# A change to a kernel

A Trainium2 kernel in raw Bass. Each change is traced through the code before it is run; then its result is given, and at the end why.

## The inputs

From the reference program:

~~~python
D_MODEL = 1024
BATCH = 1
SEQ = 1024
DEPTH = 1
DEC_BATCH = 8
DEC_SEQ = 16
PAST_LEN = 1024
CHUNK = 64
HEAD_DIM = 64
WINDOW = 128
WIN_CHUNKS = WINDOW // CHUNK
WIN_ROWS = WIN_CHUNKS * CHUNK
BAND = (WIN_CHUNKS + 1) * CHUNK
A_HEADS = 8
A_KV_HEADS = 2
A_GROUP = A_HEADS // A_KV_HEADS
A_WIDTH = A_HEADS * HEAD_DIM
A_KV_COLS = A_KV_HEADS * HEAD_DIM
B_HEADS = 4
B_V_DIM = 2 * HEAD_DIM
B_WIDTH = B_HEADS * B_V_DIM
B_QK_COLS = B_HEADS * 2 * HEAD_DIM
MIX_WIDTH = A_WIDTH + B_WIDTH
PLE_DIM = 256
Q_BLOCK = 128
NORM_EPS = 1e-6
SUBLN_EPS = 1e-5
NEG_INF = -1e30
IN_SIZES = (A_WIDTH, A_KV_COLS, A_KV_COLS, A_WIDTH, B_QK_COLS, B_QK_COLS, B_WIDTH, B_WIDTH)
IN_COLS = sum(IN_SIZES)
SPLIT_AT = tuple(int(c) for c in np.cumsum(IN_SIZES)[:-1])
kernel_name = 'hymba_swa_sink_diffattn_alibi_streaming_step'
_drawn_inputs = setup_inputs
def setup_inputs(seed: int = 0) -> dict:
    key = jax.random.key(seed)
    ks = jax.random.split(key, 24)
    f = jnp.float32
    n = lambda k, shape, s=1.0: (jax.random.normal(k, shape, f) * s).astype(f)
    return {
        'x_prompt': n(ks[0], (BATCH, SEQ, D_MODEL)),
        'x_sample': n(ks[1], (DEC_BATCH, DEC_SEQ, D_MODEL)),
        'cache_a_k': n(ks[2], (DEPTH, DEC_BATCH, WIN_ROWS, A_KV_HEADS, HEAD_DIM)),
        'cache_a_v': n(ks[3], (DEPTH, DEC_BATCH, WIN_ROWS, A_KV_HEADS, HEAD_DIM)),
        'cache_b_k': n(ks[4], (DEPTH, DEC_BATCH, PAST_LEN, B_HEADS, 2 * HEAD_DIM)),
        'cache_b_v': n(ks[5], (DEPTH, DEC_BATCH, PAST_LEN, B_HEADS, B_V_DIM)),
        'p_prompt': n(ks[6], (DEPTH, BATCH, SEQ, PLE_DIM)),
        'p_sample': n(ks[7], (DEPTH, DEC_BATCH, DEC_SEQ, PLE_DIM)),
        'pre_norm_g': 1.0 + n(ks[8], (DEPTH, D_MODEL), 0.05),
        'post_norm_g': 1.0 + n(ks[9], (DEPTH, D_MODEL), 0.05),
        'w_in': n(ks[10], (DEPTH, D_MODEL, IN_COLS), D_MODEL ** -0.5),
        'a_sinks': n(ks[11], (DEPTH, A_HEADS), 0.5),
        'b_lambda_q1': n(ks[12], (DEPTH, HEAD_DIM), 0.1),
        'b_lambda_k1': n(ks[13], (DEPTH, HEAD_DIM), 0.1),
        'b_lambda_q2': n(ks[14], (DEPTH, HEAD_DIM), 0.1),
        'b_lambda_k2': n(ks[15], (DEPTH, HEAD_DIM), 0.1),
        'b_subln_g': 1.0 + n(ks[16], (DEPTH, B_V_DIM), 0.05),
        'w_out': n(ks[17], (DEPTH, MIX_WIDTH, D_MODEL), MIX_WIDTH ** -0.5),
        'w_gate': n(ks[18], (DEPTH, D_MODEL, D_MODEL), D_MODEL ** -0.5),
        'w_ple': n(ks[19], (DEPTH, PLE_DIM, D_MODEL), PLE_DIM ** -0.5),
        'ple_norm_g': 1.0 + n(ks[20], (DEPTH, D_MODEL), 0.05),
    }
def setup_inputs(seed=0):
    import zlib
    import numpy as np
    out = dict(_drawn_inputs(seed))
    spreads = {}
    factors = {'a_sinks': 5.123, 'b_lambda_q2': 8.0, 'ple_norm_g': 3.191}
    for name, (base, spread) in spreads.items():
        noise = np.random.default_rng([zlib.crc32(name.encode()), seed]).standard_normal(out[name].shape)
        drawn = base * np.exp(spread * noise) if base else spread * noise
        out[name] = __import__('jax').numpy.asarray(drawn.astype(out[name].dtype))
    for name, factor in factors.items():
        out[name] = (out[name] * factor).astype(out[name].dtype)
    return out
~~~

## The kernel

This version passes the check below. Parts that the changes do not touch are left out, as marked.

~~~python
from contextlib import ExitStack
import numpy as np
import concourse.bass as bass
from concourse import mybir
F32 = mybir.dt.float32
F32R = mybir.dt.float32r
ALU = mybir.AluOpType
ACT = mybir.ActivationFunctionType
AX_X = mybir.AxisListType.X
P = 128
D = 1024
KT = D // P
SEQ = 1024
NT = SEQ // P
DEC = 8
DSEQ = 16
TOK = SEQ + DEC * DSEQ
TT = TOK // P
NCH = 3
RUN = TOK // NCH
PAST = 1024
CHUNK = 64
# ... lines 23 to 25 left out
HD = 64
AG = 4
BH = 4
# ... lines 29 to 35 left out
HIGHEST = 3e38
SCALE = HD ** -0.5
NZ = 8
NKV = 5
NQ = 8
NB_IN = 2 * NKV + NQ
G_IN = NB_IN // 2
def wait(eng, sem, value):
    if not isinstance(value, int) or value > 0:
        eng.wait_ge(sem, value)
def pipeline(eng, lags, pieces, period):
    most, end = max(lags), pieces[-1][0]
    def tick(group, newest, piece=None):
        for i, lag in enumerate(lags):
# ... lines 50 to 58 left out
    for last, steps in pieces:
# ... lines 60 to 73 left out
    pipeline(eng, [lag for lag, _ in steps], [(last, [step for _, step in steps])], period)
def encoder_step(nc, xT, pT, w_in, w_out, w_gate, w_ple, gains, lam_in, sinks, tables,
# ... lines 76 to 78 left out
    with ExitStack() as whole:
        qo = whole.enter_context(nc.sbuf_tensor("qo", [P, 8, TOK], F32))
# ... lines 81 to 85 left out
        w_slot = [whole.enter_context(nc.sbuf_tensor(name, [P, KT, P], dtype))
                  for name, dtype in (("w_raw", F32), ("w_hi", F32R), ("w_lo", F32R))]
        early = whole.enter_context(nc.sbuf_tensor("strip_then_z", [P, SEQ], F32))
        with ExitStack() as attention:
            at = nc.sbuf_base
            plane = attention.enter_context(nc.sbuf_tensor("plane", [P, 2 * KT * TOK], F32))
            split = nc.alloc_sbuf_tensor_at("split", [P, 2 * KT * TOK], F32R, offset=at)
            kT = plane[:, 0:5 * TOK].rearrange("p (b t) -> p b t", b=5)
            v_tok = plane[:, 5 * TOK:10 * TOK].rearrange("p (t c) -> p t c", t=TT)
            upper = plane[:, 10 * TOK:]
            x_raw, _ = gate_operands(plane)
            x_lo, x_hi = gate_operands(split)
            diff_q = DiffQ(nc, attention, early, lam_in, tables)
# ... lines 99 to 110 left out
def gate_operands(plane):
    def tiles(first):
# ... lines 113 to 118 left out
    for newest in range(last * period + max(lag for lag, _ in steps)):
        for lag, step in steps:
# ... lines 121 to 123 left out
class Maker:
    def __init__(self, nc, ctx, phase):
        self.nc, self.ctx, self.phase = nc, ctx, phase
    def sb(self, name, shape, dtype=F32):
        return self.ctx.enter_context(self.nc.sbuf_tensor(f"{self.phase}_{name}", shape, dtype))
    def ps(self, name, shape):
        return self.ctx.enter_context(self.nc.psum_tensor(f"{self.phase}_{name}", shape, F32))
    def sem(self, name):
        return self.ctx.enter_context(self.nc.semaphore(f"{self.phase}_{name}"))
class Warm:
    def __init__(self, nc, ctx):
        self.tile = ctx.enter_context(nc.sbuf_tensor("warm", [P, P], mybir.dt.bfloat16))
        self.cleared = ctx.enter_context(nc.semaphore("warm_cleared"))
# ... lines 137 to 139 left out
        for _ in range(times):
            pe.matmul(bank.rearrange("p (n c) -> p n c", c=P), self.tile[:],
                      self.tile[:, None, :].to_broadcast([P, 512 // P, P]), start=True, stop=True)
class Rsqrt:
    STEPS = 5
    def __init__(self, mk, name, rows, cols, width, eps, places=None):
        if places is None:
            places = [mk.sb(f"{name}_{what}", [rows, cols])[:] for what in ("mean", "root", "guess", "rstd")]
        self.v, self.s, self.y, self.out = places
        self.by_dve = mk.sem(name + "_dve")
        self.by_act = mk.sem(name + "_act")
        self.width, self.eps = width, eps
    def mean(self, dve, total):
        dve.tensor_scalar(self.v, total, 1.0 / self.width, self.eps, ALU.mult, ALU.add).then_inc(self.by_dve, 1)
    def scalar(self, act, before=0):
        act.wait_ge(self.by_dve, self.STEPS * before + 1)
        act.activation(self.s, self.v, ACT.Sqrt).then_inc(self.by_act, 1)
    def invert(self, dve, before=0):
        done = self.STEPS * before
        dve.wait_ge(self.by_act, before + 1)
        dve.reciprocal(self.y, self.s).then_inc(self.by_dve, 1)
        dve.wait_ge(self.by_dve, done + 2)
        dve.scalar_tensor_tensor(out=self.s, in0=self.y, scalar=-0.5, in1=self.y,
                                 op0=ALU.mult, op1=ALU.mult).then_inc(self.by_dve, 1)
        dve.wait_ge(self.by_dve, done + 3)
        dve.tensor_tensor(self.v, self.s, self.v, ALU.mult).then_inc(self.by_dve, 1)
        dve.wait_ge(self.by_dve, done + 4)
        dve.scalar_tensor_tensor(out=self.out, in0=self.v, scalar=1.5, in1=self.y,
                                 op0=ALU.add, op1=ALU.mult).then_inc(self.by_dve, 1)
        dve.wait_ge(self.by_dve, done + 5)
    def vector(self, dve, total, before=0):
        self.mean(dve, total)
        self.invert(dve, before)
def three_passes(pe, out, w_hi, w_lo, x_hi, x_lo, start, stop):
    pe.matmul(out, w_hi, x_hi, start=start, stop=False)
    pe.matmul(out, w_hi, x_lo, start=False, stop=False)
    return pe.matmul(out, w_lo, x_hi, start=False, stop=stop)
# ... lines 177 to 182 stand in the diff
    return x.rearrange("p (n c) -> p n c", n=NCH)
def project(nc, xT, w_in, gains, tables, h_dram, vnew_dram, kT_out, vT_out,
            ka_cache, va_cache, rolled_k, rolled_v, qo, kT, v_tok, upper, consts, gain, w_slot, diff_q):
# ... lines 186 to 191 stand in the diff
        rms = upper[:, 4 * TOK:5 * TOK]
        w_raw = [w_slot[0][:], upper[:, 5 * TOK:5 * TOK + KT * P].rearrange("p (k c) -> p k c", k=KT)]
        w_hi = [w_slot[1], mk.sb("w_hi1", [P, KT, P], F32R)]
# ... lines 195 to 198 left out
        x_raw = qo
        acc = [mk.ps(f"acc{s}", [P, NCH, 512]) for s in range(2)]
# ... lines 201 to 205 left out
        w_in_sem = [mk.sem(f"w_in{s}") for s in range(2)]
        v_stored, others_stored = mk.sem("v_stored"), mk.sem("others_stored")
        x_hi_done, x_lo_done = mk.sem("x_hi_done"), mk.sem("x_lo_done")
        squared, added, first_scaled = mk.sem("squared"), mk.sem("added"), mk.sem("first_scaled")
        w_hi_done, w_lo_done = mk.sem("w_hi_done"), mk.sem("w_lo_done")
        product = mk.sem("product")
# ... lines 212 to 221 stand in the diff
            return j + 2
        warm = Warm(nc, ctx)
        block = ctx.enter_context(nc.Block())
        @block.sync
        def _(sp):
            for n in range(NCH):
                sp.dma_start(run(x_raw[:, 0, :], n), run(xT[:, 0, :], n)).then_inc(x_first[n], 16)
            for k in range(1, KT):
                if k == KT // 2:
                    sp.dma_start(w_raw[1], w_in[NZ + 1]).then_inc(w_in_sem[1], 16)
                sp.dma_start(x_raw[:, k, :], xT[:, k, :]).then_inc(x_in[k], 16)
            sp.dma_start(consts[:], tables["consts"]).then_inc(consts_in, 16)
            diff_q.load(sp)
# ... lines 235 to 241 stand in the diff
                    sp.dma_start(h_dram[k], x_raw[:, k, :]).then_inc(h_stored, 16)
            sp.dma_start(rolled_k, ka_cache[:, :, DSEQ:WIN]).then_inc(others_stored, 16)
            sp.dma_start(rolled_v, va_cache[:, DSEQ:WIN, :]).then_inc(others_stored, 16)
            sp.wait_ge(v_copied, NKV * 3)
            sp.dma_start(vnew_dram, v_tok[:, TT - 1, :]).then_inc(others_stored, 16)
            sp.wait_ge(others_stored, 16 * (NKV + 3))
            sp.wait_ge(v_stored, 16 * NKV)
            sp.wait_ge(h_stored, 16 * KT)
        @block.scalar
        def _(act):
            def high(j):
                act.wait_ge(w_in_sem[j % 2], 16 * (j // 2 + 1))
                wait(act, product, j - 1)
                act.activation(w_hi[j % 2][:], w_raw[j % 2], ACT.Copy).then_inc(w_hi_done, 1)
# ... lines 256 to 258 left out
            def x_high(k):
                act.wait_ge(x_in[k], 16)
                act.activation(x_hi[:, k, :], x_raw[:, k, :], ACT.Copy,
                               scale=g_pre[:, k:k + 1]).then_inc(x_hi_done, 1)
# ... lines 263 to 273 left out
            for n in range(NCH):
                act.wait_ge(x_first[n], 16)
                act.activation(run(x_hi[:, 0, :], n), run(x_raw[:, 0, :], n), ACT.Copy,
                               scale=g_pre[:, 0:1]).then_inc(x_hi_done, 1)
# ... lines 278 to 290 left out
            for j in range(2, NB_IN):
# ... lines 292 to 295 left out
                if j == 3:
                    act.wait_ge(first_scaled, 1)
                    act.dma_start(kT_out[0], kT[:, 0, :]).then_inc(others_stored, 16)
# ... lines 299 to 302 left out
                if 2 <= j - 2 < 2 * NKV:
                    g, r = divmod(j - 2, 2)
                    if r == 0:
                        act.wait_ge(evacuated, j - 1)
                        act.dma_start(kT_out[g], kT[:, g, :]).then_inc(others_stored, 16)
                    else:
# ... lines 309 to 314 stand in the diff
            for j in range(2, NB_IN):
                pool.wait_ge(w_hi_done, splits(j))
                pool.wait_ge(product, j - 1)
                pool.tensor_tensor(w_lo[j % 2][:], w_raw[j % 2], w_hi[j % 2][:].bitcast(F32),
                                   ALU.subtract).then_inc(w_lo_done, 1)
            pool.wait_ge(w_lo_done, splits(NB_IN - 1))
        @block.tensor
        def _(pe):
# ... lines 323 to 352 left out
            def spread_squares():
                pe.wait_ge(added, KT)
                pe.wait_ge(consts_in, 16)
                for n in range(NCH):
# ... lines 357 to 363 stand in the diff
                    return
                pe.wait_ge(w_lo_done, splits(2 * g + r))
                pe.wait_ge(evacuated, 2 * g + r - 1)
                for k in range(KT):
                    if isinstance(g, int) and g == 1 and r == 0:
                        if k == NORM_AT:
                            spread_squares()
                    if isinstance(g, int) and g == 1:
# ... lines 372 to 374 left out
                            turn(0, 1)
                        elif r == 1 and k == FIRST_TURN_AT + 1:
# ... lines 377 to 386 stand in the diff
                wait(pe, v_copied, 3 * g + (0, -1, 1)[j])
                for t in range(n):
# ... lines 389 to 391 left out
            def turn_v(g, r):
                if r == 0 or isinstance(g, int) and g == 0:
                    return
                pe.wait_ge(evacuated, 2 * g + 2)
                for j in range(2):
# ... lines 397 to 403 stand in the diff
                dve.wait_ge(w_hi_done, done)
                dve.tensor_tensor(w_lo[r][:, rows, :], w_raw[r][:, rows, :], w_hi[r][:, rows, :].bitcast(F32),
                                  ALU.subtract).then_inc(w_lo_done, 1)
            def x_low(part, k, done):
                dve.wait_ge(x_hi_done, done)
                dve.scalar_tensor_tensor(out=part(x_lo[:, k, :]), in0=part(x_raw[:, k, :]), scalar=g_pre[:, k:k + 1],
                                         in1=part(x_hi[:, k, :]).bitcast(F32), op0=ALU.mult,
# ... lines 411 to 448 left out
            dve.tensor_tensor(kT[:, 0, :], kT[:, 0, :], rms, ALU.mult).then_inc(first_scaled, 1)
            dve.tensor_tensor(tmp[1], first_v, rms, ALU.mult).then_inc(first_scaled, 1)
            for j in range(2, 2 * NKV):
# ... lines 452 to 455 left out
                if r == 0:
                    to = kT[:, g, :]
                else:
                    wait(dve, v_turned, 3 * g)
                    wait(dve, v_stored, 16 * g)
                    to = tmp[1]
                dve.tensor_tensor(by_runs(to), acc_runs(r), by_runs(rms), ALU.mult).then_inc(evacuated, 1)
                k = j - 2
                dve.wait_ge(added, KT)
# ... lines 465 to 471 stand in the diff
                                         in1=by_runs(rms), op0=ALU.mult, op1=ALU.mult).then_inc(evacuated, 1)
            dve.wait_ge(evacuated, NB_IN)
class Band:
    def __init__(self, nc, ctx, sinks, tables):
        mk = Maker(nc, ctx, "band")
        self.band = mk.sb("table", [P, AG, BAND])
        self.sink_of = mk.sb("sink_of", [P, 2, AG + 1])
        self.arrived = mk.sem("arrived")
        self.sinks, self.tables = sinks, tables
    def load(self, sp):
        for m in range(2):
            for odd in range(2):
                rows, source = slice(odd * CHUNK, (odd + 1) * CHUNK), slice(m * CHUNK, (m + 1) * CHUNK)
                sp.dma_start(self.band[rows, 2 * m:2 * m + 2, :],
                             self.tables["band"][source, odd:AG:2, :]).then_inc(self.arrived, 16)
                sp.dma_start(self.sink_of[rows, m, :], self.sinks[source, :]).then_inc(self.arrived, 16)
class Ahead:
    UNITS = 5
    PER_ITEM = 4
    def __init__(self, nc, ctx, x_raw, neg_lam, sinks, tables, kb_cache, vb_cache,
                 ka_cache, va_cache, vnew_dram, h_dram, w_in, w_slot):
        mk = Maker(nc, ctx, "ahead")
        self.ring = mk.sb("ring", [P, self.UNITS * BH * 512])
# ... lines 495 to 508 left out
        self.neg_lam, self.tables, self.sinks = neg_lam, tables, sinks
        self.caches = kb_cache, ka_cache, vb_cache, va_cache, vnew_dram
        self.x_raw, self.h_dram, self.w_in, self.w_slot = x_raw, h_dram, w_in, w_slot
# ... lines 512 to 520 left out
    def load_unit(self, sp, u):
        item, part = divmod(u, self.PER_ITEM)
# ... lines 523 to 556 left out
def neg_lambda(mk, lam_in):
# ... lines 558 to 563 left out
    def vector(dve):
        dve.wait_ge(arrived, 16)
        dve.tensor_tensor(vec[:, 0:4:2, :], vec[:, 0:4:2, :], vec[:, 1:4:2, :], ALU.mult).then_inc(by_dve, 1)
# ... lines 567 to 569 left out
        dve.tensor_scalar(exps[:, 0:1], exps[:, 0:1], LAMBDA_INIT, None, ALU.add).then_inc(by_dve, 1)
# ... lines 571 to 573 left out
    def scalar(act):
        act.wait_ge(by_dve, 2)
        act.activation(exps[:], dots[:], ACT.Exp).then_inc(by_act, 1)
    return out, load, vector, scalar
class DiffQ:
    def __init__(self, nc, ctx, strip, lam_in, tables):
        mk = Maker(nc, ctx, "diff_q")
# ... lines 581 to 589 stand in the diff
        self.slot_b = [mk.sb(f"slot_b{p}", [P, P]) for p in range(2)]
        self.slot_a = [mk.sb(f"slot_a{p}", [P, P]) for p in range(2)]
        self.zeroed, self.ready, self.qo = mk.sem("zeroed"), mk.sem("ready"), qo
# ... lines 593 to 597 left out
    def place(self, pool, item, r):
        tokens = slice(SEQ + item * DSEQ, SEQ + (item + 1) * DSEQ)
        for m in range(2):
            rows = slice(m * HD, (m + 1) * HD)
            pool.tensor_copy(self.slot_b[r][rows, :].rearrange("p (h m t) -> p h m t", h=BH, m=2)[:, :, m],
                             self.qo[rows, BH:2 * BH, tokens]).then_inc(self.ready, 1)
            pool.tensor_copy(self.slot_a[r][rows, m * HD:(m + 1) * HD].rearrange("p (g t) -> p g t", g=AG),
                             self.qo[rows, 0:AG, tokens]).then_inc(self.ready, 1)
# ... lines 606 to 651 stand in the diff
        block = ctx.enter_context(nc.Block())
        @block.sync
        def _(sp):
# ... lines 655 to 658 left out
        def _(pool):
            ahead.zero_own(pool)
            ahead.keep_new_keys(pool, kT)
            ahead.split_first(pool)
# ... lines 663 to 675 stand in the diff
                    count = banks_before[i] + b
                    wait(pe, block_out, count - 1)
                    for j in range(n):
                        k = 4 * b + j
                        last = pe.transpose(blocks[:, count % 2, j * P:(j + 1) * P],
                                            prob[i % 4][:, 0, k * P:(k + 1) * P], ident)
                    last.then_inc(block_ready, 1)
            def average(i, h, t):
                pe.wait_ge(block_out, banks_before[i + 1])
                wait(pe, o_done, i - 1)
# ... lines 686 to 688 left out
                last.then_inc(av_done, 1)
            sequence([(0, scores), (3, turn), (4, average)])
        @block.vector
        def _(dve):
# ... lines 693 to 736 stand in the diff
                wait(act, av_done, i - 1)
                for b, n in banks(t):
                    count = banks_before[i] + b
                    act.wait_ge(block_ready, count + 1)
                    act.activation(turned[i % 2][:, 4 * b:4 * b + n, :],
# ... lines 742 to 757 stand in the diff
                               scale=inv[i % 8][:, 0:1]).then_inc(o_done, 1)
            sequence([(3, clear), (4, take), (0, exponent)])
            act.wait_ge(o_done, LAST)
# ... lines 761 to 766 stand in the diff
        nsink = mk.sb("nsink", [P, AG])
        slot = [spare[:, HALF * p:HALF * (p + 1)] for p in range(2)]
# ... lines 769 to 778 stand in the diff
        waited = mk.sb("waited", [P, 1])
        squares, other = (spare[:, 2 * HALF + 4 * P * i:2 * HALF + 4 * P * (i + 1)].rearrange("p (i c) -> p i c", c=P)
                           for i in range(2))
        normed = [other, squares]
        ssq = mk.sb("ssq", [P, BH * NT])
        sub = Rsqrt(mk, "sub", P, BH * NT, P, SUB_EPS)
        gain_sub = mk.sb("gain_sub", [P, 1])
        score = mk.ps("score", [P, 2, 512])
# ... lines 787 to 789 left out
        padded, nsink_done, scored = mk.sem("padded"), mk.sem("nsink_done"), mk.sem("scored")
        biased, max_ready, over_done = mk.sem("biased"), mk.sem("max_ready"), mk.sem("over_done")
        exp_done, den_done, inv_done = mk.sem("exp_done"), mk.sem("den_done"), mk.sem("inv_done")
        q_ready, scaled = mk.sem("q_ready"), mk.sem("scaled")
        block_ready, out_act, out_dve = mk.sem("block_ready"), mk.sem("out_act"), mk.sem("out_dve")
        av_done, o_out = mk.sem("av_done"), mk.sem("o_out")
# ... lines 796 to 805 left out
        def _(sp):
# ... lines 807 to 815 left out
        def _(pool):
# ... lines 817 to 825 left out
            def scale(g, r):
# ... lines 827 to 829 left out
                part = prob[item % 4][:, :, col:col + n]
# ... lines 831 to 839 left out
        def _(pe):
            def scores(g, r):
                item = 2 * g + r
                _, n = seen(g, r)
                first = (item + 1) * CHUNK - n
                pe.wait_ge(q_ready, item + 1)
                wait(pe, biased, AG * item)
                for j in range(2):
                    for m in range(2):
                        rows = slice(m * HD, (m + 1) * HD)
                        last = pe.matmul(score[:, m, j * 256:j * 256 + n],
                                         slot[r][rows, j * P:(j + 1) * P],
                                         kT[rows, 0, first:first + n], start=True, stop=True)
                last.then_inc(scored, 1)
# ... lines 854 to 862 left out
            def average(g, r):
# ... lines 864 to 867 left out
                for b in halves(g):
                    for m in range(2):
                        rows = slice(m * HD, (m + 1) * HD)
# ... lines 871 to 885 left out
        def _(dve):
            dve.wait_ge(band.arrived, 128)
            dve.wait_ge(padded, 4)
            for odd in range(2):
                rows = slice(odd * CHUNK, (odd + 1) * CHUNK)
# ... lines 891 to 894 left out
            def bias(g, r):
                item = 2 * g + r
                col, n = seen(g, r)
                dve.wait_ge(scored, item + 1)
                wait(dve, block_ready, item - 3)
                dve.memset(waited[:], 0.0)
                for s in range(AG):
                    dve.tensor_tensor_reduce(prob[item % 4][:, s, col:col + n],
                                             score[:, s // 2, (s % 2) * 256:(s % 2) * 256 + n],
                                             bias_tab[:, s, BAND - n:BAND], 1.0, HIGHEST, ALU.add, ALU.min,
                                             top[item % 4][:, s:s + 1]).then_inc(biased, 1)
                dve.wait_ge(biased, AG * (item + 1))
                dve.tensor_tensor(nmax[item % 4][:], top[item % 4][:], nsink[:], ALU.min).then_inc(max_ready, 1)
                dve.wait_ge(max_ready, item + 1)
                dve.tensor_tensor(over[item % 4][:], nmax[item % 4][:], nsink[:], ALU.subtract).then_inc(over_done, 1)
# ... lines 910 to 945 left out
            def exponent(g, r):
                item = 2 * g + r
                col, n = seen(g, r)
                act.wait_ge(over_done, item + 1)
                for s in range(AG):
                    act.activation(prob[item % 4][:, s, col:col + n], prob[item % 4][:, s, col:col + n], ACT.Exp, scale=-1.0,
                                   bias=nmax[item % 4][:, s:s + 1], accum_out=norm[item % 4][:, s:s + 1]).then_inc(exp_done, 1)
                act.activation(sink_e[item % 4][:], over[item % 4][:], ACT.Exp).then_inc(exp_done, 1)
# ... lines 954 to 988 left out
def gates_and_sample(nc, ahead, sample_q, x_raw, x_hi, x_lo, w_in, w_out, w_slot, z_sample, qo, ident):
    ROW = 2 * DSEQ
# ... lines 991 to 996 left out
        mk = Maker(nc, ctx, "smp")
        ka, va, own, new_keys = ahead.ka, ahead.va, ahead.own, ahead.new_keys
        w_raw = w_slot[0]
# ... lines 1000 to 1006 left out
        prob = mk.sb("prob", [P, PAST + 2 * P])
        turned = mk.sb("turned", [P, NB_KEYS + 2, P])
        waited = mk.sb("waited", [P, 1])
        o_b, o_a = mk.sb("o_b", [P, P]), mk.sb("o_a", [P, P])
        top, nmax, over = mk.sb("top", [P, 1]), mk.sb("nmax", [P, 2]), mk.sb("over", [P, 1])
        norm = mk.sb("norm", [P, 3])
        den = mk.sb("den", [P, 2])
        inv = [mk.sb(f"inv{p}", [P, 2]) for p in range(2)]
        coef = [mk.sb(f"coef{p}", [P, 1]) for p in range(2)]
        score = mk.ps("score", [P, 3, 512])
        blocks = mk.ps("blocks", [P, 2, 512])
        mixed = mk.ps("mixed", [P, 512])
        acc = mk.ps("acc", [P, 2, 512])
# ... lines 1020 to 1026 left out
        scored = mk.sem("scored")
        biased, max_ready, over_done = mk.sem("biased"), mk.sem("max_ready"), mk.sem("over_done")
        exp_done, den_done, inv_done = mk.sem("exp_done"), mk.sem("den_done"), mk.sem("inv_done")
        coef_done, block_ready = mk.sem("coef_done"), mk.sem("block_ready")
        out_act, out_dve = mk.sem("out_act"), mk.sem("out_dve")
        av_done, o_done, posted = mk.sem("av_done"), mk.sem("o_done"), mk.sem("posted")
# ... lines 1033 to 1104 left out
            def scores(i):
                r = i % 2
                own_tokens = slice(i * DSEQ, (i + 1) * DSEQ)
                pe.wait_ge(q_ready, PLACES * (i + 1))
                wait(pe, biased, 2 * i)
                for c in range(2):
                    ahead.wait_unit(pe, ahead.PER_ITEM * i + c)
                    keys = ahead.unit(ahead.PER_ITEM * i + c)
                    for h in range(BH):
                        rows = slice(h * ROW, (h + 1) * ROW)
                        last = pe.matmul(score[rows, c, :], slot_b[r][:, rows], keys[:, h, :], start=True, stop=True)
                    last.then_inc(k_used, 1)
                if i == 0:
                    pe.wait_ge(ahead.kept, 3)
                for h in range(BH):
                    rows = slice(h * ROW, (h + 1) * ROW)
                    pe.matmul(score[rows, 2, 0:DSEQ], slot_b[r][:, rows], new_keys[:, h + 1, own_tokens],
                              start=True, stop=True)
                pe.matmul(score_a[:, 0:DSEQ], slot_a[r][:], new_keys[:, 0, own_tokens], start=True, stop=True)
                pe.wait_ge(ahead.small_in[r], 64 * (i // 2 + 1))
                pe.matmul(score_a[:, DSEQ:DSEQ + WIN], slot_a[r][:], ka[r][:],
                          start=True, stop=True).then_inc(scored, 1)
# ... lines 1127 to 1191 left out
            def multiply(u):
                dve.wait_ge(sigmoid, u + 1)
                dve.tensor_tensor(swish[u % 2][:], acc[:, u % 2, 0:RUN], swish[u % 2][:], ALU.mult).then_inc(multiplied, 1)
            def bias(i):
                dve.wait_ge(scored, i + 1)
                wait(dve, exp_done, 3 * i)
                wait(dve, block_ready, 3 * i)
                dve.memset(waited[:], 0.0)
                dve.tensor_tensor_reduce(prob[:, 0:PAST + DSEQ], score_b, ahead.bias_b[:], 1.0, HIGHEST,
                                         ALU.add, ALU.min, nmax[:, 0:1]).then_inc(biased, 1)
                dve.tensor_tensor_reduce(prob[:, FIRST_A:PAST + 2 * P], score_a, ahead.bias_a[:], 1.0, HIGHEST,
                                         ALU.add, ALU.min, top[:]).then_inc(biased, 1)
                dve.wait_ge(biased, 2 * (i + 1))
                dve.tensor_tensor(nmax[:, 1:2], top[:], nsink[:], ALU.min).then_inc(max_ready, 1)
                dve.wait_ge(max_ready, i + 1)
                dve.tensor_tensor(over[:], nmax[:, 1:2], nsink[:], ALU.subtract).then_inc(over_done, 1)
# ... lines 1208 to 1265 left out
            def exponent(i):
                act.wait_ge(over_done, i + 1)
                wait(act, den_done, 2 * i)
                act.activation(prob[:, 0:PAST + DSEQ], prob[:, 0:PAST + DSEQ], ACT.Exp, scale=-1.0,
                               bias=nmax[:, 0:1], accum_out=norm[:, 0:1]).then_inc(exp_done, 1)
                act.activation(prob[:, FIRST_A:PAST + 2 * P], prob[:, FIRST_A:PAST + 2 * P], ACT.Exp,
                               scale=-1.0, bias=nmax[:, 1:2], accum_out=norm[:, 1:2]).then_inc(exp_done, 1)
                act.activation(norm[:, 2:3], over[:], ACT.Exp).then_inc(exp_done, 1)
# ... lines 1274 to 1308 left out
def merge(nc, w_slot, z_sample, xT, pT, w_out, w_gate, w_ple, yT, qo, ident, ones, g_sub, g_post, g_ple):
    NB = 8
    PLE0, GATE0, END = NB, 2 * NB, 3 * NB
    with ExitStack() as ctx:
        mk = Maker(nc, ctx, "mrg")
        a_hi, a_lo = mk.sb("a_hi", [P, KT, TOK], F32R), mk.sb("a_lo", [P, KT, TOK], F32R)
        mix = mk.sb("mix", [P, KT, TOK])
        x = qo
        p_emb = mk.sb("p_emb", [P, PKT, TOK])
        w_raw, w_hi, w_lo = weight_slots(mk, w_slot)
# ... lines 1319 to 1327 left out
        acc = [mk.ps(f"acc{s}", [P, NCH, 512]) for s in range(2)]
        small = mk.ps("small", [P, 2, 512])
        w_in = [mk.sem(f"w_in{s}") for s in range(2)]
# ... lines 1331 to 1340 left out
        normed, h_done = mk.sem("normed"), mk.sem("h_done")
# ... lines 1342 to 1479 left out
            def multiply(j, parts=(), between={}):
                if j > 0:
                    pe.wait_ge(w_lo_done, split_count(j))
                free_banks(j)
                for k in range(KT):
                    if k in between:
                        between[k]()
                    for s in parts:
                        pe.wait_ge(s, k + 1)
                    for n in range(NCH):
                        last = three_passes(pe, acc[j % 2][:, n, 0:RUN], w_hi[j % 2][:, k, :], w_lo[j % 2][:, k, :],
                                            run(a_hi[:, k, :], n), run(a_lo[:, k, :], n),
                                            start=(k == 0), stop=(k == KT - 1))
                last.then_inc(product, 1)
# ... lines 1494 to 1651 left out
    strip = _slopes(BH)[0] * dist
# ... lines 1653 to 1679 left out
    order = np.concatenate([a_z + window, b_z + np.arange(512)] + [c for kv in zip(ks, vs) for c in kv]
                           + [a_q + window, b_q + np.arange(512)])
# ... lines 1682 to 1690 left out
        w_in=_blocks(f["w_in"][0], order),
# ... lines 1692 to 1723 left out
~~~

## The check

Each version is built for the chip and then run in the instruction-level simulator with its race detector on. The run must end, and the outputs must be finite and agree with the reference within bounds. A version can fail by a data race, a semaphore race, a deadlock, NaN or inf, wrong values, a read of memory that it has not written, or a refusal by the build. The simulator fills memory that was never written with NaN and refuses most reads of bytes that still belong to an earlier tile.

## Change 1, to the kernel above

~~~diff
--- before.py
+++ after.py
@@ -177,6 +177,8 @@
 def weight_slots(mk, w_slot):
     own = [mk.sb(name, [P, KT, P], dtype) for name, dtype in (("w_raw1", F32), ("w_hi1", F32R), ("w_lo1", F32R))]
     return tuple([lasting, new] for lasting, new in zip(w_slot, own))
+def block_of(j):
+    return j if j < 2 * NKV else 2 * NKV + (j - 2 * NKV + BH) % NQ
 def run(x, n):
     return x[:, n * RUN:(n + 1) * RUN]
 def by_runs(x):
@@ -186,6 +188,7 @@
     ident, ones, g_pre = consts[:, 0:P], consts[:, P:2 * P], gain[:, 0:8]
     with ExitStack() as ctx:
         mk = Maker(nc, ctx, "in")
+        arena = nc.alloc_sbuf_tensor_at("opening", [P, 8 * SEQ], F32, offset=-(-nc.sbuf_base // 32) * 32)
         x_hi, x_lo = mk.sb("x_hi", [P, KT, TOK], F32R), mk.sb("x_lo", [P, KT, TOK], F32R)
         squares = [upper[:, s * TOK:(s + 1) * TOK] for s in range(2)]
         tmp = [upper[:, s * TOK:(s + 1) * TOK] for s in range(2, 4)]
@@ -212,10 +215,12 @@
         evacuated = mk.sem("evacuated")
         spread, mean_done, root_done, rms_done = mk.sem("spread"), mk.sem("mean"), mk.sem("root"), mk.sem("rms_done")
         v_turned, v_copied = mk.sem("v_turned"), mk.sem("v_copied")
-        h_done, h_stored = mk.sem("h_done"), mk.sem("h_stored")
+        h_done, h_stored, freed = mk.sem("h_done"), mk.sem("h_stored"), mk.sem("freed")
+        heads = DiffHeads(diff_q, arena, [acc[0][:, 0, :], acc[0][:, 2, :]], [diff_q.strip], qo, kT)
         first_v = kT[:, 4, :]
         HEAD = 2
         NORM_AT, LAST_TURN_AT, FIRST_TURN_AT = 1, 1, 4
+        OPEN_AT = (2, 3, 5)
         def acc_runs(r):
             return acc[r][:, :, 0:RUN]
         def splits(j):
@@ -235,7 +240,7 @@
             for j in range(2, NB_IN):
                 r = j % 2
                 sp.wait_ge(w_lo_done, splits(j - 2))
-                sp.dma_start(w_raw[r], w_in[NZ + j]).then_inc(w_in_sem[r], 16)
+                sp.dma_start(w_raw[r], w_in[NZ + block_of(j)]).then_inc(w_in_sem[r], 16)
                 k = j - 5
                 if 0 <= k < KT:
                     sp.wait_ge(h_done, k + 1)
@@ -309,6 +314,8 @@
                         copy_v(g)
                         act.wait_ge(evacuated, j - 1)
                         act.dma_start(vT_out[g], tmp[1]).then_inc(v_stored, 16)
+            for i in range(diff_q.OPENED):
+                heads.exponent(act, i)
         @block.gpsimd
         def _(pool):
             pool.wait_ge(w_lo_done, splits(1))
@@ -357,7 +364,7 @@
                     if n == 2:
                         pe.wait_ge(mean_done, 1)
                     pe.matmul(small[:, n % 2, 0:RUN], ones, run(total, n), start=True, stop=True).then_inc(spread, 1)
-            def multiply(g, r, turns_last=lambda g: not isinstance(g, int) or 2 <= g <= NKV):
+            def multiply(g, r, turns_last=lambda g: not isinstance(g, int) or 2 <= g <= NKV, amid=None):
                 if isinstance(g, int) and g == 0:
                     if r == 0:
                         first_blocks()
@@ -377,10 +384,14 @@
                             turn(0, 2)
                     elif r == 1 and k == LAST_TURN_AT and turns_last(g):
                         turn(g - 1, 2)
+                    if amid:
+                        amid(k)
                     for n in range(NCH):
                         last = three_passes(pe, acc[r][:, n, 0:RUN], w_hi[r][:, k, :], w_lo[r][:, k, :],
                                             run(x_hi[:, k, :], n), run(x_lo[:, k, :], n),
                                             start=(k == 0), stop=(k == KT - 1))
+                    if amid and k < KT - 1:
+                        last.then_inc(freed, 1)
                 last.then_inc(product, 1)
             def turn(g, j):
                 t0, n = ((0, 4), (4, 4), (8, 1))[j]
@@ -397,7 +408,15 @@
                     turn(g, j)
             def multiply_q(g, r):
                 multiply(g, r, turns_last=lambda g: isinstance(g, int) and g == NKV)
-            pipeline(pe, (0, 1), [(NKV, (multiply, turn_v)), (G_IN, (multiply_q, None))], 2)
+            def open_heads(k):
+                if k == OPEN_AT[0]:
+                    pe.wait_ge(evacuated, NB_IN - 1)
+                if k in OPEN_AT:
+                    heads.scores(pe, OPEN_AT.index(k))
+            def multiply_last(g, r):
+                multiply(g, r, turns_last=lambda g: False, amid=open_heads if r == 1 else None)
+            pipeline(pe, (0, 1), [(NKV, (multiply, turn_v)), (G_IN - 1, (multiply_q, None)),
+                                  (G_IN, (multiply_last, None))], 2)
         @block.vector
         def _(dve):
             def low(r, rows, done):
@@ -465,7 +484,14 @@
                 dve.scalar_tensor_tensor(out=x_raw[:, k, :], in0=x_raw[:, k, :], scalar=g_pre[:, k:k + 1],
                                          in1=rms, op0=ALU.mult, op1=ALU.mult).then_inc(h_done, 1)
             for j in range(2 * NKV, NB_IN):
-                k = j - 2 * NKV
+                k = block_of(j) - 2 * NKV
+                if j == NB_IN - 1:
+                    dve.wait_ge(diff_q.strip_in, 16)
+                    for i in range(diff_q.OPENED):
+                        dve.wait_ge(freed, -(-(2 * SEQ * i + SEQ + 512) // TOK))
+                        heads.bias(dve, i)
+                        if i > 0:
+                            heads.weigh(dve, i - 1)
                 dve.wait_ge(product, j + 1)
                 dve.wait_ge(h_stored, 16 * KT)
                 dve.scalar_tensor_tensor(out=by_runs(qo[:, k, :]), in0=acc_runs(j % 2), scalar=-SCALE,
@@ -581,9 +607,105 @@
         self.strip, self.strip_in = strip, mk.sem("strip_in")
         self.tables = tables
         self.neg_lam, self.load_lambda, self.lambda_vector, self.lambda_scalar = neg_lambda(mk, lam_in)
+        mk = Maker(nc, ctx, "diff")
+        self.nmax = [mk.sb(f"nmax{p}", [P, 2]) for p in range(2)]
+        self.norm = [mk.sb(f"norm{p}", [P, 2]) for p in range(2)]
+        self.part = [[mk.sb(f"part{i}{p}", [P, 2]) for p in range(2)] for i in range(2)]
+        self.inv = [mk.sb(f"inv{p}", [P, 2]) for p in range(8)]
+        self.coef = mk.sb("coef", [P, 1])
+        self.waited = mk.sb("waited", [P, 4])
+        self.scored, self.biased = mk.sem("scored"), mk.sem("biased")
+        self.exp_done, self.inv_done = mk.sem("exp_done"), mk.sem("inv_done")
+        self.coef_done, self.weighted = mk.sem("coef_done"), mk.sem("weighted")
+        self.topped, self.block_ready = mk.sem("topped"), mk.sem("block_ready")
+        self.stripped = mk.sem("stripped")
+        self.order = [(0, 3), (0, 2), (0, 1), (0, 7), (1, 0), (0, 6), (1, 1), (0, 5),
+                      (1, 2), (0, 4), (1, 3), (0, 0), (1, 7), (1, 4), (1, 6), (1, 5)]
+        for t in range(NT):
+            self.order += [(2, t), (3, NT - 1 - t)]
+        self.banks_before = [0]
+        for _, t in self.order:
+            self.banks_before.append(self.banks_before[-1] + 1 + (t >= 4))
+    OPENED = 3
     def load(self, sp):
         self.load_lambda(sp)
         sp.dma_start(self.strip[:], self.tables["strip"]).then_inc(self.strip_in, 16)
+    def pieces(self, i):
+        n = (self.order[i][1] + 1) * P
+        return [(c, min(512, n - c)) for c in range(0, n, 512)]
+    def biased_through(self, i, c):
+        return 2 * (self.banks_before[i] + c + 1)
+    def last_reader(self, i, c):
+        earlier = [e for e in range(i) if len(self.pieces(e)) > c]
+        return self.biased_through(earlier[-1], c) if earlier else 0
+    def topped_through(self, i):
+        return sum(t >= 4 for _, t in self.order[:i + 1])
+class DiffHeads:
+    def __init__(self, tiles, arena, score, strips, qo, kT):
+        self.tiles, self.score, self.strips, self.qo, self.kT = tiles, score, strips, qo, kT
+        self.prob = [arena[:, 2 * SEQ * p:2 * SEQ * (p + 1)].rearrange("p (m k) -> p m k", m=2) for p in range(4)]
+    def scores(self, pe, i):
+        tiles = self.tiles
+        h, t = tiles.order[i]
+        for piece, (c, n) in enumerate(tiles.pieces(i)):
+            wait(pe, tiles.biased, tiles.last_reader(i, piece))
+            for m in range(2):
+                rows = slice(m * HD, (m + 1) * HD)
+                last = pe.matmul(self.score[m][:, c:c + n], self.qo[rows, BH + h, t * P:(t + 1) * P],
+                                 self.kT[rows, h + 1, c:c + n], start=True, stop=True)
+            last.then_inc(tiles.scored, 1)
+    def bias(self, dve, i):
+        tiles = self.tiles
+        h, t = tiles.order[i]
+        strip = self.strips[h % 2]
+        n = (t + 1) * P
+        if i >= 4:
+            dve.wait_ge(tiles.block_ready, tiles.banks_before[i - 3])
+        for piece, (c, size) in enumerate(tiles.pieces(i)):
+            dve.wait_ge(tiles.scored, tiles.banks_before[i] + piece + 1)
+            dve.memset(tiles.waited[:, 2 * (i % 2) + piece:2 * (i % 2) + piece + 1], 0.0)
+            for m in range(2):
+                least = (tiles.nmax if t < 4 else tiles.part[piece])[i % 2]
+                dve.tensor_tensor_reduce(self.prob[i % 4][:, m, c:c + size], self.score[m][:, c:c + size],
+                                         strip[:, SEQ - n + c:SEQ - n + c + size],
+                                         1.0, HIGHEST, ALU.add, ALU.min,
+                                         least[:, m:m + 1]).then_inc(tiles.biased, 1)
+    def top(self, dve, i):
+        tiles = self.tiles
+        if tiles.order[i][1] >= 4:
+            dve.wait_ge(tiles.biased, tiles.biased_through(i, 1))
+            dve.tensor_tensor(tiles.nmax[i % 2][:], tiles.part[0][i % 2][:], tiles.part[1][i % 2][:],
+                              ALU.min).then_inc(tiles.topped, 1)
+    def invert(self, dve, i):
+        tiles = self.tiles
+        dve.wait_ge(tiles.exp_done, 2 * i + 2)
+        dve.reciprocal(tiles.inv[i % 8][:], tiles.norm[i % 2][:]).then_inc(tiles.inv_done, 1)
+    def mix(self, dve, i):
+        tiles = self.tiles
+        dve.wait_ge(tiles.inv_done, i + 1)
+        dve.scalar_tensor_tensor(out=tiles.coef[:], in0=tiles.inv[i % 8][:, 1:2], scalar=tiles.neg_lam[:, 0:1],
+                                 in1=tiles.norm[i % 2][:, 0:1], op0=ALU.mult, op1=ALU.mult).then_inc(tiles.coef_done, 1)
+        dve.wait_ge(tiles.coef_done, i + 1)
+        n = (tiles.order[i][1] + 1) * P
+        dve.scalar_tensor_tensor(out=self.prob[i % 4][:, 0, 0:n], in0=self.prob[i % 4][:, 1, 0:n],
+                                 scalar=tiles.coef[:, 0:1], in1=self.prob[i % 4][:, 0, 0:n],
+                                 op0=ALU.mult, op1=ALU.add).then_inc(tiles.weighted, 1)
+    def weigh(self, dve, i):
+        self.invert(dve, i)
+        self.mix(dve, i)
+    def exponent(self, act, i):
+        tiles = self.tiles
+        t = tiles.order[i][1]
+        wait(act, tiles.coef_done, i - 1)
+        n = (t + 1) * P
+        if t < 4:
+            act.wait_ge(tiles.biased, tiles.biased_through(i, 0))
+        else:
+            act.wait_ge(tiles.topped, tiles.topped_through(i))
+        for m in range(2):
+            act.activation(self.prob[i % 4][:, m, 0:n], self.prob[i % 4][:, m, 0:n], ACT.Exp,
+                           scale=-1.0, bias=tiles.nmax[i % 2][:, m:m + 1],
+                           accum_out=tiles.norm[i % 2][:, m:m + 1]).then_inc(tiles.exp_done, 1)
 class SampleQ:
     def __init__(self, nc, ctx, qo):
         mk = Maker(nc, ctx, "sample_q")
@@ -606,46 +728,22 @@
 def diff_prompt(nc, ahead, band, diff_q, o, qo, kT, v_tok, ident):
     with ExitStack() as ctx:
         mk = Maker(nc, ctx, "diff")
-        arena = ahead.ring
-        prob = [arena[:, 2 * SEQ * p:2 * SEQ * (p + 1)].rearrange("p (m k) -> p m k", m=2) for p in range(4)]
         turned = [mk.sb(f"turned{p}", [P, NT, P]) for p in range(2)]
-        nmax = [mk.sb(f"nmax{p}", [P, 2]) for p in range(2)]
-        norm = [mk.sb(f"norm{p}", [P, 2]) for p in range(2)]
-        part = [[mk.sb(f"part{i}{p}", [P, 2]) for p in range(2)] for i in range(2)]
-        inv = [mk.sb(f"inv{p}", [P, 2]) for p in range(8)]
-        coef = mk.sb("coef", [P, 1])
-        waited = mk.sb("waited", [P, 4])
-        neg_lam = ahead.neg_lam
         strips = [diff_q.strip, mk.sb("strip1", [P, SEQ])]
         score = [mk.ps(f"score{m}", [P, SEQ]) for m in range(2)]
         blocks = mk.ps("blocks", [P, 2, 512])
         mixed = [mk.ps(f"mixed{p}", [P, 512]) for p in range(2)]
-        scored, biased = mk.sem("scored"), mk.sem("biased")
-        exp_done, inv_done = mk.sem("exp_done"), mk.sem("inv_done")
-        coef_done, weighted, topped = mk.sem("coef_done"), mk.sem("weighted"), mk.sem("topped")
-        block_ready, block_out = mk.sem("block_ready"), mk.sem("block_out")
-        av_done, o_done, stripped = mk.sem("av_done"), mk.sem("o_done"), mk.sem("stripped")
-        order = []
-        for h in range(0, BH, 2):
-            for t in range(NT):
-                order += [(h, NT - 1 - t), (h + 1, t)] if h == 0 else [(h, t), (h + 1, NT - 1 - t)]
+        heads = DiffHeads(diff_q, ahead.ring, score, strips, qo, kT)
+        prob, inv = heads.prob, diff_q.inv
+        biased, weighted, block_ready = diff_q.biased, diff_q.weighted, diff_q.block_ready
+        stripped, block_out = diff_q.stripped, mk.sem("block_out")
+        av_done, o_done = mk.sem("av_done"), mk.sem("o_done")
+        order, banks_before = diff_q.order, diff_q.banks_before
         LAST = len(order)
-        banks_before = [0]
-        for _, t in order:
-            banks_before.append(banks_before[-1] + 1 + (t >= 4))
         def banks(t):
             return [(b, min(4, t + 1 - 4 * b)) for b in range(1 + (t >= 4))]
-        def pieces(t):
-            return [(c, min(512, (t + 1) * P - c)) for c in range(0, (t + 1) * P, 512)]
-        def biased_through(i, c):
-            return 2 * (banks_before[i] + c + 1)
-        def last_reader(i, c):
-            earlier = [e for e in range(i) if len(pieces(order[e][1])) > c]
-            return biased_through(earlier[-1], c) if earlier else 0
-        def topped_through(i):
-            return sum(t >= 4 for _, t in order[:i + 1])
         def sequence(steps):
-            for newest in range(LAST + max(lag for lag, _ in steps)):
+            for newest in range(diff_q.OPENED, LAST + max(lag for lag, _ in steps)):
                 for lag, step in steps:
                     if 0 <= newest - lag < LAST:
                         step(newest - lag, *order[newest - lag])
@@ -663,13 +761,7 @@
         @block.tensor
         def _(pe):
             def scores(i, h, t):
-                for piece, (c, n) in enumerate(pieces(t)):
-                    wait(pe, biased, last_reader(i, piece))
-                    for m in range(2):
-                        rows = slice(m * HD, (m + 1) * HD)
-                        last = pe.matmul(score[m][:, c:c + n], qo[rows, BH + h, t * P:(t + 1) * P],
-                                         kT[rows, h + 1, c:c + n], start=True, stop=True)
-                    last.then_inc(scored, 1)
+                heads.scores(pe, i)
             def turn(i, h, t):
                 pe.wait_ge(weighted, i + 1)
                 for b, n in banks(t):
@@ -693,44 +785,20 @@
             dve.wait_ge(diff_q.strip_in, 16)
             dve.tensor_scalar(strips[1][:], strips[0][:], 0.25, None, ALU.mult).then_inc(stripped, 1)
             def bias(i, h, t):
-                strip = strips[h % 2]
                 if i == LAST // 2:
-                    dve.wait_ge(biased, biased_through(i - 1, len(pieces(order[i - 1][1])) - 1))
+                    dve.wait_ge(biased, diff_q.biased_through(i - 1, len(diff_q.pieces(i - 1)) - 1))
                     dve.wait_ge(stripped, 1)
                     for old in strips:
                         dve.tensor_scalar(old[:], old[:], 0.0625, None, ALU.mult).then_inc(stripped, 1)
                 dve.wait_ge(stripped, 3 if i >= LAST // 2 else 1)
-                n = (t + 1) * P
-                if i >= 4:
-                    dve.wait_ge(block_ready, banks_before[i - 3])
-                for piece, (c, size) in enumerate(pieces(t)):
-                    dve.wait_ge(scored, banks_before[i] + piece + 1)
-                    dve.memset(waited[:, 2 * (i % 2) + piece:2 * (i % 2) + piece + 1], 0.0)
-                    for m in range(2):
-                        least = (nmax if t < 4 else part[piece])[i % 2]
-                        dve.tensor_tensor_reduce(prob[i % 4][:, m, c:c + size], score[m][:, c:c + size],
-                                                 strip[:, SEQ - n + c:SEQ - n + c + size],
-                                                 1.0, HIGHEST, ALU.add, ALU.min,
-                                                 least[:, m:m + 1]).then_inc(biased, 1)
+                heads.bias(dve, i)
             def top(i, h, t):
-                if t >= 4:
-                    dve.wait_ge(biased, biased_through(i, 1))
-                    dve.tensor_tensor(nmax[i % 2][:], part[0][i % 2][:], part[1][i % 2][:],
-                                      ALU.min).then_inc(topped, 1)
+                heads.top(dve, i)
             def invert(i, h, t):
-                dve.wait_ge(exp_done, 2 * i + 2)
-                dve.reciprocal(inv[i % 8][:], norm[i % 2][:]).then_inc(inv_done, 1)
-            def factor(i, h, t):
-                dve.wait_ge(inv_done, i + 1)
-                dve.scalar_tensor_tensor(out=coef[:], in0=inv[i % 8][:, 1:2], scalar=neg_lam[:, 0:1],
-                                         in1=norm[i % 2][:, 0:1], op0=ALU.mult, op1=ALU.mult).then_inc(coef_done, 1)
-            def weigh(i, h, t):
-                dve.wait_ge(coef_done, i + 1)
-                n = (t + 1) * P
-                dve.scalar_tensor_tensor(out=prob[i % 4][:, 0, 0:n], in0=prob[i % 4][:, 1, 0:n],
-                                         scalar=coef[:, 0:1], in1=prob[i % 4][:, 0, 0:n],
-                                         op0=ALU.mult, op1=ALU.add).then_inc(weighted, 1)
-            sequence([(0, bias), (1, invert), (0, top), (1, factor), (1, weigh)])
+                heads.invert(dve, i)
+            def mix(i, h, t):
+                heads.mix(dve, i)
+            sequence([(0, bias), (1, invert), (0, top), (1, mix)])
         @block.scalar
         def _(act):
             def clear(i, h, t):
@@ -742,16 +810,7 @@
                                    blocks[:, count % 2, 0:n * P].rearrange("p (k c) -> p k c", k=n),
                                    ACT.Copy).then_inc(block_out, 1)
             def exponent(i, h, t):
-                wait(act, coef_done, i - 1)
-                n = (t + 1) * P
-                if t < 4:
-                    act.wait_ge(biased, biased_through(i, 0))
-                else:
-                    act.wait_ge(topped, topped_through(i))
-                for m in range(2):
-                    act.activation(prob[i % 4][:, m, 0:n], prob[i % 4][:, m, 0:n], ACT.Exp,
-                                   scale=-1.0, bias=nmax[i % 2][:, m:m + 1],
-                                   accum_out=norm[i % 2][:, m:m + 1]).then_inc(exp_done, 1)
+                heads.exponent(act, i)
             def take(i, h, t):
                 act.wait_ge(av_done, i + 1)
                 act.activation(o[:, 8 * h + t, :], mixed[i % 2][:, 0:P], ACT.Copy,
@@ -761,6 +820,7 @@
 def window_prompt(nc, ahead, band, sample_q, diff_o, spare, qo, kT, v_tok, ident, g_sub):
     NORM = NCHUNK // 4
     HALF = 2 * P
+    SMALL = 3 * HALF + 14 * P
     with ExitStack() as ctx:
         mk = Maker(nc, ctx, "win")
         bias_tab = band.band
@@ -769,10 +829,8 @@
         prob = [mk.sb(f"prob{p}", [P, AG, 2 * P]) for p in range(4)]
         turned = [mk.sb("turned0", [P, 2, AG * P])[:],
                   spare[:, 3 * HALF + 6 * P:3 * HALF + 14 * P].rearrange("p (b c) -> p b c", b=2)]
-        top = [mk.sb(f"top{p}", [P, AG]) for p in range(4)]
-        nmax = [mk.sb(f"nmax{p}", [P, AG]) for p in range(4)]
-        over = [mk.sb(f"over{p}", [P, AG]) for p in range(4)]
-        sink_e = [mk.sb(f"sink_e{p}", [P, AG]) for p in range(4)]
+        top, nmax, over, sink_e = ([spare[:, SMALL + AG * (4 * i + p):SMALL + AG * (4 * i + p + 1)] for p in range(4)]
+                                   for i in range(4))
         norm = [mk.sb(f"norm{p}", [P, AG]) for p in range(4)]
         den = [mk.sb(f"den{p}", [P, AG]) for p in range(4)]
         inv = [mk.sb(f"inv{p}", [P, AG]) for p in range(4)]
~~~

### Trace

1. Hunks in diff order.
 - `block_of`: permutes blocks 10..17.
 - `arena` "opening": [P, 8192] F32, placed at the rounded base just before `x_hi`.
 - semaphore `freed`, `heads` over `acc[0]` banks 0 and 2, `OPEN_AT`.
 - SP loads `w_in[NZ + block_of(j)]`.
 - ACT: three `exponent` calls after its loop.
 - PE: `amid`, `freed` increments, `open_heads`, pipeline in three pieces.
 - DVE: `k` from `block_of`, then bias and weigh before the last evacuation.
 - `DiffQ`: 18 small tiles, nine semaphores, new `order`, `DiffHeads`.
 - `diff_prompt`: calls `heads`, `sequence` starts at 3, factor and weigh become `mix`.
 - `window_prompt`: `top, nmax, over, sink_e` move into `spare` from 2560.

2. Block permutation. j=10..13 give blocks 14..17 and j=14..17 give 10..13. DVE computes `k = block_of(j) - 2 * NKV`, so j=10 writes `qo[:, 4, :]` and j=17 writes `qo[:, 3, :]`. Load and destination use the same function, and the eight values are distinct. `x_raw` is `qo`, so may row 4 be overwritten at j=10? `dve.wait_ge(h_stored, 16 * KT)` covers all eight rows, whatever the order.

3. Score inputs. Items 0..2 are (0,3), (0,2), (0,1), with n = 512, 384, 256. They read `qo[rows, 4, ...]` and `kT[rows, 1, ...]`. PE waits `evacuated >= 17` at k=2. That covers j=2 (kT block 1) and j=10 (qo block 4).

4. PSUM. Block 17 has r=1 and accumulates in `acc[1]`; the scores go to `acc[0]`. The last reader of `acc[0]` is the evacuation of j=16, the 17th, so the same wait closes it. The two row halves, rows 0-63 and 64-127, can run together. They write banks 0 and 2, not one bank, so the row-tile collision described by the Trainium skill's PSUM page does not arise. scores(1) waits `biased >= 2` and scores(2) waits `biased >= 4`, so DVE has left the bank each time.

5. Arena over `x_hi`. One `x_hi` row is 1152 floats. Item 0 touches floats 0..511 and 1024..1535, rows 0 and 1; its wait is ceil(1536/1152) = 2. Item 1 touches 2048..2431 and 3072..3455, rows 1 and 2; ceil(3584/1152) = 4. Item 2 touches 4096..4351 and 5120..5375, rows 3 and 4; ceil(5632/1152) = 5. `freed` rises on the last run's third pass of each k below 7, and the tensor engine page says matmuls complete in program order, so value v means rows 0..v-1 are no longer read. The other printed reader of `x_hi` is the low split early on, long finished.

6. Can PE and DVE block each other? PE at k=2: `freed` will reach 2, scores(0) has no bias wait. DVE bias(0) needs freed 2 and scored 1. PE at k=3 needs biased 2: met. After k=3 `freed` is 4, so bias(1) runs. PE at k=5 needs biased 4: met. DVE then enters weigh(0), which waits `exp_done >= 2`. ACT reaches exponent(0) after its loop, whose last `high(17)` needs product 16 and its weight load, and the printed evacuated waits there stay at or below 10. PE needs nothing more from DVE, ends block 17, and product reaches 18. No cycle in the printed lines.

7. Small tiles. exponent(2) writes `norm[0]`; it waits `coef_done >= 1`, and mix(0) read `norm[0]` in that instruction, with invert(0) before it. bias(2) writes `nmax[0]`; DVE has passed invert(0), which waited for both exponents of item 0. Item 0's bias sums are two increments, and `biased_through(0, 0)` is 2, so exponent(0) sees both halves.

8. Strip and lambda. DVE waits `strip_in` 16 before bias; h=0 uses index 0 of the one-entry list. mix reads `neg_lam`; the calls of `lambda_vector` are in left-out lines. The former diff_prompt DVE body, printed from its first line, does not make it and read the value without a local wait, so the writer must be earlier; its position inside project cannot be read.

9. Handover to diff_prompt. newest starts at 3. DVE does bias(3), invert(2), top(3), mix(2); items 0 and 1 were weighed in project. PE does scores(3), turn(0); ACT does clear(0), exponent(3). No item is skipped or doubled. invert(2) waits `exp_done >= 6`, turn(0) waits `weighted >= 1`, and scores(3) waits biased 6 for piece 0, all on semaphores that live in the attention scope.

10. Same bytes? diff_prompt reads items 0..2 from `ahead.ring`, 10240 floats, its first tile. They agree with the arena only if the base at Ahead's allocation equals that at project's entry. Lines 99 to 110 are left out, so this is not shown; nothing printed contradicts it. `alloc_sbuf_tensor_at` already overlays `split` on `plane`.

11. The new order. Head 0 has t = 3,2,1,7,6,5,4,0; head 1 has 0,1,2,3,7,4,6,5: each complete, with heads 2 and 3 from i=16. The strip rescale at `LAST // 2` = 16 therefore still falls between them. For i=4 (t=0), bias writes `nmax[0]` directly, last read by exponent(2), closed by invert(2) at newest 3. A middle case, i=10 (t=3): invert(8) ran at newest 9. `prob[i % 4]` reuse waits `banks_before[i - 3]`, computed from the same order. At i=16 the wait uses pieces(15), t=5, two pieces.

12. Pipeline pieces. Groups 5..7 use `multiply_q`, group 8 `multiply_last`. Turning block 4's last part belongs to group 5, still in `multiply_q`. The body of `pipeline` is partly left out; `open_heads` does not use g, and step None was already passed.

13. Window tiles. `turned[1]` ends at 768 + 1792 = 2560 = `SMALL`; the new four take 64 floats to 2624, clear of squares and other (512..1535). All are written by DVE or ACT before reading. The size of `spare` is not printed. All stay SBUF views accepted by `[:]` and `[:, s:s + 1]`.

14. Names and space. DiffQ's "diff" names and those left in diff_prompt (turned, strip1, score, blocks, mixed, block_out, av_done, o_done) are disjoint. Growth is 18 tiles, at most 576 bytes if each takes 32. Project is tight: plane 73728, x 73728, qo 36864, w_slot 12288, early 4096, w_hi1 4096 = 204800 bytes, plus unseen tiles, against about 212992. The total cannot be formed, since the remaining tiles are left out.

15. Weighing. No printed line yields a fault. The riskiest new access is DVE writing probabilities over `x_hi` while PE still multiplies; `dve.wait_ge(freed, -(-(2 * SEQ * i + SEQ + 512) // TOK))` closes it. The remaining doubt lies in the address match with `ring` and in space. The forecast is that it passes.

Verdict before the run: it passes the check (chance of passing: 77 in 100).

### Result

The version read memory that it had not written, or went out of bounds.

~~~text
RuntimeError: Attempt to read data for sbuf tensor ahead_ring (id: 43) accessed memory that's potentially conflicting with
  - opening_50 (line 191, 
~~~

## Trying a fix

The message, cut after "line 191, ", says that a read through `ahead_ring` met bytes belonging to `opening_50`, the tensor of the `arena` line. In `project`, `heads.bias`, `heads.exponent` and `heads.weigh` write items 0 to 2 through `arena`. `diff_prompt` then builds `heads` over `ahead.ring` and starts `sequence` at 3, so the likely first offender is `mix(2)`: it reads `prob[2]`, written only as "opening". Equal addresses, which step 10 asks for, would not be enough: for most reads, the bytes have to be read through the tensor that wrote them. The line `heads = DiffHeads(diff_q, ahead.ring, score, strips, qo, kT)` set this off. A repair can carry the writing tensor across; `diff_q` reaches both functions, so no left-out call changes. Every later use of `prob` goes through `heads`.

~~~diff
--- before.py
+++ after.py
@@ -189,5 +189,5 @@
     with ExitStack() as ctx:
         mk = Maker(nc, ctx, "in")
-        arena = nc.alloc_sbuf_tensor_at("opening", [P, 8 * SEQ], F32, offset=-(-nc.sbuf_base // 32) * 32)
+        arena = diff_q.arena = nc.alloc_sbuf_tensor_at("opening", [P, 8 * SEQ], F32, offset=-(-nc.sbuf_base // 32) * 32)
         x_hi, x_lo = mk.sb("x_hi", [P, KT, TOK], F32R), mk.sb("x_lo", [P, KT, TOK], F32R)
         squares = [upper[:, s * TOK:(s + 1) * TOK] for s in range(2)]
@@ -734,5 +734,5 @@
         blocks = mk.ps("blocks", [P, 2, 512])
         mixed = [mk.ps(f"mixed{p}", [P, 512]) for p in range(2)]
-        heads = DiffHeads(diff_q, ahead.ring, score, strips, qo, kT)
+        heads = DiffHeads(diff_q, diff_q.arena, score, strips, qo, kT)
         prob, inv = heads.prob, diff_q.inv
         biased, weighted, block_ready = diff_q.biased, diff_q.weighted, diff_q.block_ready
~~~

Writer and reader of items 0 to 2 become one tensor, and its 8192 floats hold all four `prob` slots, so the refusal should go. No space or semaphore count changes. Later loads write `ahead.ring` before it is read. The risk is an address mismatch: if other tiles are allocated between `project` and `Ahead`, the arena could lie over them and their data. That placement is in left-out lines; a pass is more likely than not. Chance of passing: 77 in 100.

The patched version passed the check.

The run confirms that one handle for writer and reader satisfies the check; the patched version was not run on a chip. If `ring` starts where the arena does, the program does the same as before and only the check is quieted. The patch adds no order and gives up nothing. The cause lists `heads.weigh` for items 0 to 2, but `heads.weigh(dve, i - 1)` reaches only 0 and 1. The forecast on later ring loads guesses at left-out lines.

## Why change 1 failed

The rule comes from the check's own text: contents belong to the tensor that wrote them. Before the change `sequence` started at item 0, so `bias` wrote every item through `arena = ahead.ring` before it was read there.

On a chip an operand is a start address and steps, as the SBUF page of the Trainium skill says; a tensor name carries nothing. If both bases are equal, which no printed line proves, only the checker objects.

The trace in hindsight. Step 10 went wrong. It named the exact pair, "diff_prompt reads items 0..2 from `ahead.ring`", then tested only whether the addresses agree, and so took equal bytes to be readable under any name. The check's text, that the simulator "refuses most reads of bytes that still belong to an earlier tile", should have been set beside step 9, which takes up `turn(0)` and `mix(2)` without the `bias` and `exponent` that write those items. Those two facts decide the case.

Step 10 also cited `split` over `plane` as support. The printed lines show that overlay being allocated, not a value written through one name and read through the other, so it proved nothing.

Step 15 named the riskiest access as the write over `x_hi`, which `freed` orders; the read under another name deserved that place. Its sentence "No printed line yields a fault" is false: `heads = DiffHeads(diff_q, ahead.ring, score, strips, qo, kT)` is printed in the diff. The address doubt of steps 10 and 15 is not settled by the patched version either, since its reads follow the arena wherever it lies.

Step 14's count of 18 tiles is right (2 + 2 + 4 + 8 + 1 + 1), as are the `freed` values 2, 4 and 5 in step 5.

To carry over. When a change carries data from one scope to another through an overlaid SBUF tensor, check that the reads use the same tensor handle as the last write; for most reads, equal addresses and correct waits do not satisfy this simulator.
